# A change to a kernel

A Trainium2 kernel in raw Bass. Each change is traced through the code before it is run; then its result is given, and at the end why.

## The inputs

From the reference program:

~~~python
D_MODEL = 1024
BATCH = 1
SEQ = 256
DEPTH = 1
DEC_BATCH = 8
DEC_SEQ = 4
PAST_LEN = 2048
PAGE_SIZE = 128
ML_H = 4
ML_DK = 128
ML_DV = 128
ML_W = ML_H * ML_DV
MLSTM_CHUNK = 64
GD_H = 4
GD_DK = 128
GD_DV = 128
GD_W = GD_H * GD_DV
GD_CONV_CH = 2 * GD_H * GD_DK + GD_W
CONV_W = 4
GDN_CHUNK = 64
XA_H = 4
XA_DH = 128
XA_W = XA_H * XA_DH
MEM_LEN = 256
N_GROUPS = 4
EXPERTS_PER_GROUP = 4
N_EXPERTS = N_GROUPS * EXPERTS_PER_GROUP
TOP_K_IN_GROUP = 2
D_EXPERT = 512
EPS = 1e-6
IN_SIZES = (ML_H * ML_DK, ML_H * ML_DK, ML_W, ML_H, ML_H, ML_W,
            GD_CONV_CH, GD_H, GD_H, GD_W,
            XA_W,
            D_MODEL, D_MODEL, D_MODEL)
N_IN = sum(IN_SIZES)
kernel_name = 'hybrid_mlstm_gdn_memxattn_hmoe_step'
~~~

The reference program's inputs, by name, type and shape:

~~~text
x_prompt: float32 [1, 256, 1024]
x_sample: float32 [8, 4, 1024]
mem_prompt: float32 [1, 256, 1024]
cache_mem_k: float32 [1, 8, 256, 4, 128]
cache_mem_v: float32 [1, 8, 256, 4, 128]
state_mlstm_C: float32 [1, 8, 4, 128, 128]
state_mlstm_n: float32 [1, 8, 4, 128]
state_mlstm_m: float32 [1, 8, 4]
state_gdn_S: float32 [1, 8, 4, 128, 128]
state_gdn_conv: float32 [1, 8, 3, 1536]
norm_mix: float32 [1, 1024]
w_in: float32 [1, 1024, 7696]
b_igate: float32 [1, 4]
b_fgate: float32 [1, 4]
mlstm_norm: float32 [1, 512]
conv_w: float32 [1, 4, 1536]
a_log: float32 [1, 4]
dt_bias: float32 [1, 4]
gdn_norm: float32 [1, 128]
mem_norm: float32 [1, 1024]
w_mem_kv: float32 [1, 1024, 1024]
w_br_mlstm: float32 [1, 512, 1024]
w_br_gdn: float32 [1, 512, 1024]
w_br_xattn: float32 [1, 512, 1024]
w_out: float32 [1, 1024, 1024]
norm_ffn: float32 [1, 1024]
w_router_group: float32 [1, 1024, 4]
b_router_group: float32 [1, 4]
w_router_expert: float32 [1, 1024, 16]
b_router_expert: float32 [1, 16]
w_exp_gate: float32 [1, 16, 1024, 512]
w_exp_up: float32 [1, 16, 1024, 512]
w_exp_down: float32 [1, 16, 512, 1024]
final_norm: float32 [1024]
~~~

## The kernel

This version passes the check below. Parts that the changes do not touch are left out, as marked.

~~~python
from contextlib import ExitStack
import numpy as np
import concourse.bass as bass
from concourse import mybir
F32 = mybir.dt.float32
I32 = mybir.dt.int32
ALU = mybir.AluOpType
ACT = mybir.ActivationFunctionType
AX = mybir.AxisListType
D = 1024
KD = D // 128
SEQ, NB, DS = 256, 8, 4
# ... lines 13 to 15 left out
H, DH = 4, 128
# ... lines 17 to 25 left out
G, EG = 4, 4
E = G * EG
# ... lines 28 to 30 left out
RING, UNIT = 6, 4096
# ... lines 32 to 80 left out
def build(nc, a, out):
# ... lines 82 to 84 left out
    def sem(name):
        return ctx.enter_context(nc.semaphore(name))
    ring = sb("ring", 128, RING, UNIT)
    cst = sb("cst", 128, C_N)
    ones = sb("ones", 128, 128)
    hT = sb("hT", 128, KD, T)
    brT = [sb(f"brT{j}", 128, H, T) for j in range(3)]
    small = sb("small", 128, SMALL)
    arena = sb("arena", 128, ARENA)
    flag = ctx.enter_context(nc.sbuf_tensor("flag", [1, 1], I32))
    PS = ctx.enter_context(nc.psum_tensor("PS", [128, 8, 512], F32))
    ident = cst[:, C_ID:C_ID + 128]
    at = [0]
    def tiny(*shape):
        n = int(np.prod(shape[1:]))
        v = small[0:shape[0], at[0]:at[0] + n]
        at[0] += n
        assert at[0] <= SMALL
        if len(shape) == 3:
            v = v.rearrange("p (a b) -> p a b", b=shape[2])
        if len(shape) == 4:
            v = v.rearrange("p (a b c) -> p a b c", b=shape[2], c=shape[3])
        return v
    def place(start, *shape):
        n = int(np.prod(shape[1:]))
        assert start + n <= ARENA, (start, shape)
        v = arena[0:shape[0], start:start + n]
        if len(shape) == 3:
            v = v.rearrange("p (a b) -> p a b", b=shape[2])
        if len(shape) == 4:
            v = v.rearrange("p (a b c) -> p a b c", b=shape[2], c=shape[3])
        return v, start + n
    NV = 3 * KD + H + 1 + NB * H
    vecT = tiny(128, NV)
    tailT = tiny(128, NCT, HIST * (NB + 1))
    V_MIX, V_MEM, V_ML, V_GD, V_FFN = 0, KD, 2 * KD, 2 * KD + H, 2 * KD + H + 1
    V_N0 = V_FFN + KD
    cwT = tiny(128, NCT, NB * HIST + CW)
    ss = tiny(128, 5)
    rstd = tiny(128, 5)
    gffn = tiny(128, KD)
    bias4 = tiny(H, 5)
    brb = tiny(128, 20)
    m0 = tiny(H, NB)
    dec = tiny(128, H, NCH)
    gl = tiny(128, H, NCH)
    cols = tiny(128, 3, 8, H)
    hs4 = tiny(128, 12, H)
    nst = tiny(128, NB * H + H)
    rst = tiny(128, 3)
    negmax = tiny(128, H)
    psumx = tiny(128, H)
    COL_RS, COL_W, COL_IW, COL_EN, COL_G, COL_B, COL_EG, COL_KD = range(8)
# ... lines 138 to 143 stand in the diff
        return full[b], n + 1
    def bank_of(name):
        return PS[:, uses[name][0], :]
    def freed(name):
        return free[uses[name][0]]
    dve_step, act_step = sem("dve_step"), sem("act_step")
    steps = {"dve": 0, "act": 0}
    def dstep(ins):
        steps["dve"] += 1
        ins.then_inc(dve_step, 1)
        nc.vector.wait_ge(dve_step, steps["dve"])
    def astep(ins):
        steps["act"] += 1
        ins.then_inc(act_step, 1)
        nc.scalar.wait_ge(act_step, steps["act"])
    S = {}
    def sg(name):
        if name not in S:
            S[name] = sem(name)
        return S[name]
    def taken(name):
        b, n = uses[name]
        return free[b], n + 1
    def lv(t, k):
        return LEVELS * t + k
    def spare(start, *shape):
        n = int(np.prod(shape[1:]))
        assert start + n <= (RING - RING0) * UNIT
        v = ring[0:shape[0], RING0:RING, :].rearrange("p a b -> p (a b)")[:, start:start + n]
        if len(shape) == 3:
            v = v.rearrange("p (a b) -> p a b", b=shape[2])
        if len(shape) == 4:
            v = v.rearrange("p (a b c) -> p a b c", b=shape[2], c=shape[3])
        return v, start + n
    KT, p = place(0, 128, H, MEM)
    memv, p = place(p, 128, 2, W)
    A0 = p
    xin, p = place(5828, 128, 5, D)
    memT, p = place(p, 128, KD, MEM)
    junk, p = place(p, 128, D)
    wg, p = place(p, 128, KD, 16)
    vrow, p = place(p, NV, 128)
    crow, p = place(p, NB * HIST + CW, CCH)
    memk, p = place(p, 128, 2, W)
    cin, p = place(A0, 128, NCT, HIST + SEQ)
    cis, p = place(p, 128, NCT, NB * (HIST + DS))
    B0 = p
    q_t, p = place(p, 128, 3, W)
# ... lines 192 to 219 left out
    Cs, _ = spare((RING - RING0) * UNIT - H * NB * DA, 128, H, NB, DA)
# ... lines 221 to 226 left out
    mixT, _ = place(M0, 128, KD, T)
# ... lines 228 to 272 left out
    xrows = nc.dram_tensor("moe_in", (E * SLOTS, D), F32, kind="Internal").ap()
    zrows = nc.dram_tensor("moe_out", (E * SLOTS, D), F32, kind="Internal").ap()
# ... lines 275 to 279 left out
    hg, p = place(M0, 128, KD, 4 * SLOTS)
# ... lines 281 to 312 left out
    wr = tiny(128, KD, 20)
# ... lines 314 to 334 left out
    units.append(("kvK", cols_of(a["w_mem_kv"][0], 0)))
    units.append(("kvV", cols_of(a["w_mem_kv"][0], W)))
    for name, o in (("q", O_Q), ("k", O_K), ("v", O_V), ("mo", O_MO), ("g0", O_GQKV), ("g1", O_GQKV + W),
                    ("g2", O_GQKV + 2 * W), ("xq", O_XQ), ("gout", O_GOUT)):
        units.append((name, cols_of(w_in, o)))
    for kind, j, n in (("br", 0, 0), ("gate", 0, 0), ("gate", 0, 1), ("gate", 2, 0), ("br", 2, 0), ("gate", 2, 1),
                       ("gate", 1, 0), ("gate", 1, 1), ("br", 1, 0)):
        if kind == "br":
            w = a[("w_br_mlstm", "w_br_gdn", "w_br_xattn")[j]][0]
            units.append((("br", j), w.rearrange("(c p) n -> p c n", p=128)))
        else:
            units.append((("gate", j, n), cols_of(w_in, O_GATE + j * D + n * 512)))
    for n in range(2):
        units.append((("out", n), cols_of(a["w_out"][0], n * 512)))
    NU = len(units)
    unit_no = {name: n for n, (name, _) in enumerate(units)}
    unit_last = {}
    def unit_ready(name):
        n = unit_no[name]
        return ring_full[n % RING0], 16 * (n // RING0 + 1)
    def unit(name):
        return ring[:, unit_no[name] % RING0, :]
    GROUP = [("xT", j, (5, 6, 7, 5)[j]) for j in range(4)] + [("gu", e, e % 2) for e in range(4)]
    GROUP += [("aT", e, 2) for e in range(4)] + [("dn", j, 3 + j % 2) for j in range(4)]
    g_uses, g_count = {}, [0] * 8
    for kind, j, b in GROUP:
        g_uses[(kind, j)] = (b, g_count[b])
        g_count[b] += 1
    g_base = [0] * 8
    G_PAIRS = [("gu", 0), ("gu", 1), ("gu", 2), ("gu", 3), ("d", 0), ("d", 1)]
    Z_SIGNALS = (16 * G, 16 * (G - 1))
    PAIR_SLOTS = [6, 4, 2, 0]
    NPAIR = len(PAIR_SLOTS)
    slot_before = [max((n for n in range(NU) if n % RING0 == s_), default=-1) if s_ < RING0 else -1
                   for s_ in range(8)]
    def pair_no(kind, e, g):
        return 6 * g + G_PAIRS.index(("gu", e) if kind in "gu" else ("d", e // 2))
    def gslot(kind, e, g):
        return PAIR_SLOTS[pair_no(kind, e, g) % NPAIR] + ((kind == "u") if kind in "gu" else e % 2)
    def gunits(s_):
        if s_ < RING:
            return ring[:, s_:s_ + 2, :]
        return arena[:, 0:2 * PAIR_STEP].rearrange("p (a b) -> p a b", a=2)[:, :, 0:UNIT]
    def gunit(kind, e, g):
        s_ = gslot(kind, e, g)
        return ring[:, s_, :] if s_ < RING else arena[:, (s_ - RING) * PAIR_STEP:(s_ - RING) * PAIR_STEP + UNIT]
    def pair_rows(rows, pr_, g):
        r = SLOTS * (EG * g + 2 * pr_)
        return rows[r:r + 2 * SLOTS, :]
    def z_written(pr_, p, g):
        return sg(f"z_out{pr_}"), Z_SIGNALS[pr_] * p + 16 * g
    def gready(kind, e, p, g):
# ... lines 387 to 392 stand in the diff
    def gfilled(kind, j, p, g):
        b, n = g_order(kind, j, p, g)
        return full[b], n + 1
    def gtaken(kind, j, p, g):
        b, n = g_order(kind, j, p, g)
        return free[b], n
    def moved(kind, j, p, g):
        b, n = g_order(kind, j, p, g)
        return free[b], n + 1
    def gbank(kind, j):
        return PS[:, g_uses[(kind, j)][0], :]
    def gfull(kind, j):
        return full[g_uses[(kind, j)][0]]
    def gfree(kind, j):
        return free[g_uses[(kind, j)][0]]
    FILL = [[[0], [1], [2], [3], [4]], [[5], [6], [7], [], [8]], [[9], [], [10], [11], [], []]]
    PARTS = [(j, nn, t, x) for j in (0, 2) for nn in range(2) for t in range(3) for x in ((0, 1, 2) if t < 2 else (3,))]
    PART_AT = [{"raw": 2, "forms": 2, "KK": 1, "level": 1, "vn": 1, "hb": 1}] * 2 + \
        [{"raw": 2, "forms": 0, "KK": 1, "level": 1, "vn": 0, "hb": 1}]
    block = ctx.enter_context(nc.Block())
    @block.tensor
    def _(pe):
        def use(name, b):
            uses[name] = (b, count[b])
            if count[b]:
                pe.wait_ge(free[b], count[b])
            count[b] += 1
            return PS[:, b, :]
        def turn_rows(j, banks):
            n = NS if j == 2 else 128
            for hf, b in enumerate(banks):
                o = use(("xT", j, hf), b)
                for c in range(4):
                    ins = pe.transpose(o[:, c * n:(c + 1) * n],
                                       xin[0:n, j, 512 * hf + 128 * c:512 * hf + 128 * c + 128],
                                       ident[0:n, 0:n])
                ins.then_inc(full[b], 1)
        pe.wait_ge(sg("id_in"), 16)
        pe.wait_ge(sg("xin3"), 16)
        turn_rows(3, (0, 1))
        pe.wait_ge(sg("vrow_in"), 16 * 6)
        o = use("vec", 6)
        pe.transpose(o[:, 0:NV], vrow, ident[0:NV, 0:NV]).then_inc(full[6], 1)
        pe.wait_ge(sg("xin4"), 16)
        turn_rows(4, (2, 3))
        def samples(o, src, chunks, w, done):
            for k in range(chunks):
                for c in range(4):
                    ins = pe.matmul(o[NS * c:NS * c + NS, 0:128], src[:, k, SEQ:T], w(k)[:, 128 * c:128 * c + 128],
                                    start=(k == 0), stop=(k == chunks - 1))
            ins.then_inc(done, 1)
        def project(name, src, tiles, banks):
            pe.wait_ge(*unit_ready(name))
            for t, b in zip(tiles, banks):
                t0, n = TILES[t]
                o = use((name, t), b)
                if t == 2:
                    samples(o, src, KD, lambda k: unit(name)[:, 512 * k:512 * k + 512], full[b])
                    continue
                for k in range(KD):
                    ins = pe.matmul(o[0:n, :], src[:, k, t0:t0 + n], unit(name)[:, 512 * k:512 * k + 512],
                                    start=(k == 0), stop=(k == KD - 1))
# ... lines 455 to 458 left out
        for k in range(KD):
            if k % 2 == 0:
                pe.wait_ge(*(unit_ready("kvK") if k == 6 else (sg(f"kvK{k // 2}"), 16)))
            for t in range(2):
                ins = pe.matmul(oo[t], memT[:, k, 128 * t:128 * t + 128], unit("kvK")[:, 512 * k:512 * k + 512],
                                start=(k == 0), stop=(k == KD - 1))
                if k == KD - 1:
# ... lines 466 to 488 left out
        for k in range(KD):
            for j in range(4):
                ins = pe.matmul(o[32 * j:32 * j + 4, 0:T], wg[:, k, 4 * j:4 * j + 4], hT[:, k, :],
                                start=(k == 0), stop=(k == KD - 1))
# ... lines 493 to 517 left out
        def turn(name, b, src, n):
            o = use(name, b)
            for h in range(H):
                ins = pe.transpose(o[:, h * n:(h + 1) * n], src[:, 128 * h:128 * h + 128], ident[0:n, 0:n])
            ins.then_inc(full[b], 1)
        def fill(k):
# ... lines 524 to 528 left out
            for kk in range(KD):
                ins = pe.matmul(o[:, 0:T], unit(u)[:, 512 * kk + 128 * c:512 * kk + 128 * c + 128],
                                hT[:, kk, :], start=(kk == 0), stop=(kk == KD - 1))
# ... lines 532 to 711 left out
        def merge_part(j, nn, t, x):
# ... lines 713 to 721 left out
            if x < 2:
                for k in range(4 * x, 4 * x + 4):
                    ins = pe.matmul(PS[:, bg, :], hT[:, k, t0:t0 + n], wg_(k), start=(k == 0), stop=(k == KD - 1))
# ... lines 725 to 733 left out
            if x == 3:
                samples(PS[:, bg, :], hT, KD, wg_, full[bg])
# ... lines 736 to 763 left out
        for t, (t0, n) in enumerate(TILES):
# ... lines 765 to 809 left out
                    ins = pe.matmul(o[0:n, h * n:(h + 1) * n], Xm[0:n, h * n:(h + 1) * n],
                                    Um[0:n, h * n:(h + 1) * n], start=True, stop=True)
                ins.then_inc(full[1], 1)
                part_at(t, "level")
            pe.wait_ge(*taken(("YT", t, nl - 1)))
            pe.wait_ge(sg("gv"), t + 1)
            o = use(("wT", t), 3)
            for h in range(H):
                ins = pe.matmul(o[:, h * n:(h + 1) * n], kbg[0:n, 128 * h:128 * h + 128],
                                Um[0:n, h * n:(h + 1) * n], start=True, stop=True)
            ins.then_inc(full[3], 1)
            pe.wait_ge(*taken(("wT", t)))
            pe.wait_ge(*taken(("QK", t)))
            if t < 2:
                for c in range(2):
                    r = slice(L * c, L * c + L)
                    if t or c:
                        pe.wait_ge(*taken(("So", t, c - 1) if c else ("So", t - 1, 1)))
                    else:
                        pe.wait_ge(sg("S0"), 1)
                    o = use(("vn", t, c), 4)
                    for h in range(H):
                        hc = slice(h * n + L * c, h * n + L * c + L)
                        hv = slice(128 * h, 128 * h + 128)
                        pe.matmul(o[r, hv], Um[0:n, hc], raw[0:n, 2, hv], start=(h == 0), stop=False,
                                  skip_group_check=True)
                        ins = pe.matmul(o[r, hv], kbT[:, hc], Sp[:, hv], start=False, stop=(h == H - 1),
                                        skip_group_check=True)
                    ins.then_inc(full[4], 1)
                    part_at(t, "vn")
                    pe.wait_ge(*taken(("vn", t, c)))
                    o = use(("So", t, c), 0)
                    for h in range(H):
                        hv = slice(128 * h, 128 * h + 128)
                        ins = pe.matmul(o[:, hv], kd[r, hv], vn[r, hv], start=True, stop=True)
                    ins.then_inc(full[0], 1)
                    o = use(("go", t, c), 1)
                    for h in range(H):
                        hc = slice(h * n + L * c, h * n + L * c + L)
                        hv = slice(128 * h, 128 * h + 128)
                        pe.matmul(o[r, hv], qdT[:, hc], Sp[:, hv], start=(h == 0), stop=False,
                                  skip_group_check=True)
                        ins = pe.matmul(o[r, hv], QKT[r, hc], vn[r, hv], start=False, stop=(h == H - 1),
                                        skip_group_check=True)
                    ins.then_inc(full[1], 1)
            else:
                hc = [slice(h * n, (h + 1) * n) for h in range(H)]
                hv = [slice(128 * h, 128 * h + 128) for h in range(H)]
# ... lines 858 to 865 stand in the diff
                              skip_group_check=True)
                for b in range(NB):
                    for h in range(H):
                        ins = pe.matmul(o[hp[h], 0:DH], nwm[:, h, b, :], Ss[h][:, b, :], start=False,
                                        stop=(b == NB - 1), skip_group_check=True)
                ins.then_inc(full[4], 1)
                o = use("go2", 1)
                for b in range(NB):
                    for h in range(H):
                        pe.matmul(o[hp[h], 0:DH], qdm[:, h, b, :], Ss[h][:, b, :], start=(b == 0), stop=False,
                                  skip_group_check=True)
                pe.wait_ge(*taken("vn2"))
                for h in range(H):
                    ins = pe.matmul(o[hp[h], 0:DH], QKT[0:n, hc[h]], vns[:, hv[h]], start=False, stop=True,
                                    skip_group_check=True)
                ins.then_inc(full[1], 1)
            part_at(t, "hb")
            if t < 2:
                turn_raw(t + 1)
            else:
                merge_part(1, 0, 1, 0)
                states_out(0)
                merge_part(1, 0, 1, 1)
            pe.wait_ge(sg("hb"), t + 1)
            turn(("hbT", t), 4, kb[0:n, :], n)
        while parts_done[0] < len(PARTS):
            merge_part(*PARTS[parts_done[0]])
            parts_done[0] += 1
        pe.wait_ge(*taken(("hbT", 2)))
        def turn_mixed(t, hf):
            pe.wait_ge(sg("mixed"), 3 * hf + t + 1)
            t0, n = TILES[t]
            o = use(("mixT", t, hf), hf)
            if t == 2:
                pe.transpose(o[:, 0:128], mixs[:, hf, :], ident).then_inc(full[hf], 1)
                return
            for c in range(4):
                ins = pe.transpose(o[:, c * n:(c + 1) * n],
                                   mixed[0:n, t, 512 * hf + 128 * c:512 * hf + 128 * c + 128],
                                   ident[0:n, 0:n])
            ins.then_inc(full[hf], 1)
        for nn in range(2):
            for t in range(3):
                for x in ((0, 1, 2) if nn else (2,)) if t < 2 else (3,):
                    merge_part(1, nn, t, x)
                if nn == 0:
                    states_out(t + 1)
                if nn == 1:
# ... lines 914 to 926 left out
        def logits(t):
            t0, n = TILES[t]
            for k in range(KD):
                if k % 4 == 0:
                    pe.wait_ge(*taken(("x2T", t, k // 4)))
                ins = pe.matmul(lg[0:n, 20 * t:20 * t + 20], x2T[:, k, t0:t0 + n], wr[:, k, :],
                                start=(k == 0), stop=(k == KD - 1))
# ... lines 934 to 973 left out
        def pick_rows(pr_):
            pe.wait_ge(sg("h2p"), 3)
            pe.wait_ge(sg("pick"), pr_ + 1)
            for hf in range(2):
                pe.wait_ge(*gtaken("xT", 2 * pr_ + hf, 0, 0))
                o = gbank("xT", 2 * pr_ + hf)
                for c in range(4):
                    for t, (t0, n) in enumerate(TILES):
                        ins = pe.matmul(o[:, 128 * c:128 * c + 128],
                                        h2p[0:n, t, 512 * hf + 128 * c:512 * hf + 128 * c + 128],
                                        pick[pr_][0:n, t, :], start=(t == 0), stop=(t == 2))
                ins.then_inc(gfull("xT", 2 * pr_ + hf), 1)
        def turn_slots(pr_, p, g):
            if g == 0 and isinstance(p, int) and pr_ < FIRST_PAIRS:
                pick_rows(pr_)
                return
            pe.wait_ge(*((sg(f"xg{pr_}"), 16 * (3 * p + g)) if g else
                         (sg(f"xf{pr_}"), 16 * (p + (pr_ >= FIRST_PAIRS)))))
            for hf in range(2):
                pe.wait_ge(*gtaken("xT", 2 * pr_ + hf, p, g))
                o = gbank("xT", 2 * pr_ + hf)
                for c in range(4):
                    ins = pe.transpose(o[:, 128 * c:128 * c + 128],
                                       xg[pr_][:, 512 * hf + 128 * c:512 * hf + 128 * c + 128], ident)
                ins.then_inc(gfull("xT", 2 * pr_ + hf), 1)
        def group(p, g):
            if g == 0:
                turn_slots(0, p, 0)
            for e in range(EG):
                gate_up(e, p, g)
                if e == 1 and g == 0:
                    turn_slots(1, p, 0)
                if e == 1 and g < G - 1:
                    turn_slots(0, p, g + 1)
                if e == 2:
                    turn_act(0, p, g)
                    turn_act(1, p, g)
                if e == 3 and g < G - 1:
                    turn_slots(1, p, g + 1)
            turn_act(2, p, g)
            down(0, p, g)
            turn_act(3, p, g)
            down(1, p, g)
        def gate_up(e, p, g):
            pe.wait_ge(*gready("g", e, p, g))
            pe.wait_ge(*gready("u", e, p, g))
            pe.wait_ge(*gtaken("gu", e, p, g))
            o = gbank("gu", e)
            w = gunits(gslot("g", e, g))
# ... lines 1023 to 1028 stand in the diff
                                    start=(k == 0), stop=(k == KD - 1))
            ins.then_inc(gfull("gu", e), 1)
        def turn_act(e, p, g):
            pe.wait_ge(sg("act"), (4 * p + g) * 4 + (e + 1))
            pe.wait_ge(*gtaken("aT", e, p, g))
            o = gbank("aT", e)
            for c in range(2):
                ins = pe.transpose(o[:, 128 * c:128 * c + 128], actb[:, e % 2, 128 * c:128 * c + 128], ident)
            ins.then_inc(gfull("aT", e), 1)
# ... lines 1038 to 1059 stand in the diff
        most = pe.value_load(flag[0:1, 0:1], min_val=0, max_val=T)
        with pe.If(most > SLOTS):
            with pe.Fori(1, PASSES) as p:
                for g in range(G):
                    group(p, g)
    @block.sync
    def _(sp):
        def load_unit(n, name, src):
            sp.dma_start(unit(name).rearrange("p (c n) -> p c n", c=src.shape[1]), src) \
                .then_inc(ring_full[n % RING0], 16)
        sp.dma_start(ident, a["table"][:, C_ID:C_ID + 128]).then_inc(sg("id_in"), 16)
        for j in (3, 4):
            sp.dma_start(xin[:, j, :], a["mem_prompt"][0, 128 * (j - 3):128 * (j - 2), :]).then_inc(sg(f"xin{j}"), 16)
        r = 0
        for x, n in ((a["norm_mix"][0], KD), (a["mem_norm"][0], KD), (a["mlstm_norm"][0], H),
                     (a["gdn_norm"][0], 1), (a["norm_ffn"][0], KD)):
            sp.dma_start(vrow[r:r + n, :], x.rearrange("(r c) -> r c", c=128)).then_inc(sg("vrow_in"), 16)
            r += n
        sp.dma_start(vrow[r:r + NB * H, :],
                     a["state_mlstm_n"][0].rearrange("b h k -> (b h) k")).then_inc(sg("vrow_in"), 16)
        for k in range(0, KD, 2):
            sp.dma_start(unit("kvK")[:, 512 * k:512 * k + 1024].rearrange("p (c n) -> p c n", c=2),
                         units[0][1][:, k:k + 2, :]).then_inc(ring_full[0] if k == 6 else sg(f"kvK{k // 2}"), 16)
        for j, (t0, n) in enumerate(TILES):
            x = a["x_prompt"][0, t0:t0 + n, :] if j < 2 else a["x_sample"].rearrange("b s d -> (b s) d")
            sp.dma_start(xin[0:n, j, :], x).then_inc(sg(f"xin{j}"), 16)
        load_unit(1, *units[1])
        sp.dma_start(cst[:, C_NEGP:C_N], a["table"][:, C_NEGP:C_N]).then_inc(sg("cst_in"), 16)
        sp.dma_start(wg[:, :, 0:8], w_in[:, O_IF:O_IF + 8].rearrange("(c p) n -> p c n", p=128)) \
            .then_inc(sg("wg_in"), 16)
        sp.dma_start(wg[:, :, 8:16], w_in[:, O_GAB:O_GAB + 8].rearrange("(c p) n -> p c n", p=128)) \
            .then_inc(sg("wg_in"), 16)
        zrow = a["table"][:, C_Z:C_Z + D].unsqueeze(1)
        def last_reader(q, p):
            g, j = divmod(q, 6)
            kind, e = G_PAIRS[j]
            return gfilled("gu", e, p, g) if kind == "gu" else gfilled("dn", 2 * e + 1, p, g)
        def load_pair(q, p):
            first = isinstance(p, int)
            g, j = divmod(q, 6)
# ... lines 1100 to 1106 stand in the diff
                sp.wait_ge(sg("Ss_out"), 16 * H)
            elif s_ == 6:
                sp.wait_ge(*filled(("hbT", 2)))
                sp.wait_ge(sg("kv_out"), 32)
# ... lines 1111 to 1127 stand in the diff
                    sp.dma_start(xg[pr_], pair_rows(xrows, pr_, 0)).then_inc(sg(f"xf{pr_}"), 16)
            if q == 6 * G - 1:
                for ex in (2, 3):
                    src = a["w_exp_down"][0, EG * g + ex].rearrange("(c p) n -> p c n", p=128)
                    dst = gunit("d", ex, g).rearrange("p (c n) -> p c n", c=4)
                    sp.dma_start(dst[:, :, 512:1024], src[:, :, 512:1024]) \
                        .then_inc(ring_full[gslot("d", ex, g)], 16)
        def load_pairs(p):
            for q in range(1 if isinstance(p, int) else 0, 6 * G):
                load_pair(q, p)
            for nn in range(2):
                sp.wait_ge(*moved("dn", 2 + nn, p, G - 1))
                sp.dma_start(pair_rows(zrows, 1, G - 1)[:, 512 * nn:512 * nn + 512],
                             outp[1][:, 512 * nn:512 * nn + 512]).then_inc(sg("z_last"), 16)
        for n, (name, src) in enumerate(units[2:], 2):
            if n == NU - 1:
                load_pair(0, 0)
            if n >= RING0:
                sp.wait_ge(*filled(unit_last[units[n - RING0][0]]))
            load_unit(n, name, src)
            if unit_no["gout"] <= n < unit_no["gout"] + 2:
                r = 512 * (n - unit_no["gout"])
                sp.dma_start(xrows[r:r + 512, :].rearrange("(p c) n -> p c n", p=128), bc(zrow, 128, 4, D)) \
                    .then_inc(sg("zeroed"), 16)
        load_pairs(0)
        sp.wait_ge(sg("flag"), 1)
        most = sp.value_load(flag[0:1, 0:1], min_val=0, max_val=T)
        with sp.If(most > SLOTS):
            with sp.Fori(1, PASSES) as p:
                sp.wait_ge(sg("added"), p)
                load_pairs(p)
        for i, t in enumerate(LAST_ORDER):
            t0, n = TILES[t]
            y = out["y_prompt"][0, t0:t0 + n, :] if t < 2 else out["y_sample"].rearrange("b s d -> (b s) d")
            sp.wait_ge(sg("y"), i + 1)
            sp.dma_start(y, x2[0:n, t, :]).then_inc(sg("y_out"), 16)
        sp.wait_ge(sg("y_out"), 48)
    @block.gpsimd
    def _(pool):
        small_in = sg("small_in")
        for dst, src in ((bias4[:, 0:1], a["b_igate"][0]), (bias4[:, 1:2], a["b_fgate"][0]),
                         (bias4[:, 2:3], a["dt_bias"][0]), (bias4[:, 3:4], a["a_log"][0])):
            pool.dma_start(dst, src.rearrange("(n a) -> n a", a=1)).then_inc(small_in, 16)
        pool.dma_start(brb[:, 0:G], a["b_router_group"][0].partition_broadcast(128)).then_inc(small_in, 16)
        pool.dma_start(brb[:, G:20], a["b_router_expert"][0].partition_broadcast(128)).then_inc(small_in, 16)
        pool.dma_start(rset, a["table"][0:H, C_RST:C_RST + T]).then_inc(small_in, 16)
        pool.dma_start(m0, a["state_mlstm_m"][0].rearrange("b h -> h b"), allow_slow_non_contiguous=True) \
            .then_inc(small_in, 16)
        pool.dma_start(gffn, a["norm_ffn"][0].rearrange("(p c) -> p c", c=KD)).then_inc(small_in, 16)
# ... lines 1177 to 1184 left out
            pool.dma_start(out["mem_k"][0, 0, 128 * m:128 * m + 128].rearrange("m h d -> m (h d)"),
                           memk[:, m, :]).then_inc(sg("memk_out"), 16)
            pool.wait_ge(*taken(("kvV", m)))
            pool.dma_start(out["mem_v"][0, 0, 128 * m:128 * m + 128].rearrange("m h d -> m (h d)"),
                           memv[:, m, :]).then_inc(sg("kv_out"), 16)
        pool.dma_start(wr[:, :, 0:G], a["w_router_group"][0].rearrange("(c p) n -> p c n", p=128)) \
            .then_inc(sg("wr_in"), 16)
        pool.dma_start(wr[:, :, G:20], a["w_router_expert"][0].rearrange("(c p) n -> p c n", p=128)) \
            .then_inc(sg("wr_in"), 16)
        pool.wait_ge(sg("rows"), 1)
        pool.dma_start(out["m_p"][0].rearrange("b h -> h b"), ROW_M[:, SEQ - 1:SEQ],
                        allow_slow_non_contiguous=True) \
            .then_inc(sg("m_out"), 16)
        pool.dma_start(out["m_s"][0].rearrange("b h -> h b"), ROW_M[:, SEQ + DS - 1:T:DS],
                        allow_slow_non_contiguous=True) \
            .then_inc(sg("m_out"), 16)
        for h in range(H):
            pool.dma_start(Cs[:, h, :, 0:DH], a["state_mlstm_C"][0, :, h].rearrange("b k v -> k b v")) \
                .then_inc(sg("Cs_in"), 16)
        pool.wait_ge(sg("Cp"), 1)
        pool.dma_start(out["C_p"][0, 0].rearrange("h k v -> k h v"), Cp[:, :, 0:DH]).then_inc(sg("Cp_out"), 16)
        for h in range(H):
            pool.wait_ge(sg("Cs"), h + 1)
            pool.dma_start(out["C_s"][0, :, h].rearrange("b k v -> k b v"), Cs[:, h, :, 0:DH]) \
                .then_inc(sg("Cs_out"), 16)
        pool.wait_ge(*taken("nT"))
        pool.dma_start(out["n_s"][0].rearrange("b h k -> (b h) k"), nrow[0:NB * H, :]).then_inc(sg("n_out"), 16)
        pool.dma_start(out["n_p"][0, 0], nrow[NB * H:NB * H + H, :]).then_inc(sg("n_out"), 16)
        pool.wait_ge(*taken(("tail", 2)))
        pool.dma_start(out["conv_p"][0, 0], tails[0:HIST, :]).then_inc(sg("tail_out"), 16)
        pool.dma_start(out["conv_s"][0].rearrange("b s c -> (b s) c"), tails[HIST:, :]).then_inc(sg("tail_out"), 16)
        pool.wait_ge(sg("Cs_out"), 16 * H)
        pool.wait_ge(sg("Cp_out"), 16)
        pool.wait_ge(*filled(("haT", 2)))
        for b in range(NB):
            if b >= 2:
                pool.wait_ge(*filled(("KbT", b - 2, 1)))
            pool.dma_start(Kb[b % 2], a["cache_mem_k"][0, b].rearrange("(c p) h d -> p c (h d)", p=128)) \
                .then_inc(sg(f"Kb{b % 2}"), 16)
            for v in range(4) if b == 1 else ():
                pool.dma_start(Vb[v], a["cache_mem_v"][0, v].rearrange("(c p) h d -> p c (h d)", p=128)) \
                    .then_inc(sg(f"Vb{v}"), 16)
        for b in range(4, NB):
            pool.wait_ge(sg("V_read"), b - 3)
            pool.dma_start(Vb[b % 4], a["cache_mem_v"][0, b].rearrange("(c p) h d -> p c (h d)", p=128)) \
                .then_inc(sg(f"Vb{b % 4}"), 16)
        pool.wait_ge(*filled("hcs"))
        for h in range(H):
# ... lines 1233 to 1239 stand in the diff
        pool.wait_ge(sg("Sp_out"), 16)
        pool.wait_ge(*filled(("hbT", 2)))
        for t, (t0, n) in enumerate(TILES):
            x = a["x_prompt"][0, t0:t0 + n, :] if t < 2 else a["x_sample"].rearrange("b s d -> (b s) d")
            pool.dma_start(x2[0:n, t, :], x).then_inc(sg("x2_in"), 16)
        for h in range(H):
            pool.wait_ge(sg("Ssd"), h + 1)
            pool.dma_start(out["S_s"][0, :, h].rearrange("b k v -> k b v"), Ss[h]).then_inc(sg("Ss_out"), 16)
        pool.dma_start(gfin, a["final_norm"].partition_broadcast(128)).then_inc(sg("gfin_in"), 16)
        ticks = [0]
        def waited(p):
            if not isinstance(p, int):
                pool.wait_ge(sg("tick"), POOL_TICKS * (p - 1) + (ticks[0] + 1))
                pool.tensor_tensor(tick, ident[0:1, 0:1], ident[0:1, 0:1], ALU.mult).then_inc(sg("tick"), 1)
                ticks[0] += 1
        def scatter_rows():
            for t, (t0, n) in enumerate(TILES):
                for k in range(2):
                    pool.indirect_dma_start(xrows, bass.IndirectOffsetOnAxis(sid[0:n, 2 * t + k:2 * t + k + 1], 0),
                                            h2p[0:n, t, :], None, bounds_check=E * SLOTS - 1, oob_is_err=False) \
                        .then_inc(sg("x_out"), 16)
        def gather_rows(signal):
            for t in LAST_ORDER:
                n = TILES[t][1]
                for k in range(2):
                    pool.indirect_dma_start(gat[0:n, t, k, :], None, zrows,
                                            bass.IndirectOffsetOnAxis(sid[0:n, 2 * t + k:2 * t + k + 1], 0),
                                            bounds_check=E * SLOTS - 1, oob_is_err=False) \
                        .then_inc(sg(f"{signal}{t}"), 16)
        def read_slots(pr_, p, g):
            waited(p)
            pool.dma_start(xg[pr_], pair_rows(xrows, pr_, g)).then_inc(sg(f"xg{pr_}"), 16)
        def slots_group(p, g):
            if g == 0:
                pool.wait_ge(sg("x_out"), 96 * (p + 1))
                for pr_ in range(2):
                    pool.wait_ge(*gfilled("xT", 2 * pr_ + 1, p, 0))
                    read_slots(pr_, p, 1)
            for pr_ in range(2):
                if g + 2 < G:
                    pool.wait_ge(*gfilled("xT", 2 * pr_ + 1, p, g + 1))
                    read_slots(pr_, p, g + 2)
            for pr_ in range(2):
                if (g, pr_) == (G - 1, 1):
                    continue
                for nn in range(2):
                    pool.wait_ge(*moved("dn", 2 * pr_ + nn, p, g))
                waited(p)
                pool.dma_start(pair_rows(zrows, pr_, g), outp[pr_]).then_inc(sg(f"z_out{pr_}"), 16)
            if g == G - 1:
# ... lines 1290 to 1298 left out
        for g in range(G):
# ... lines 1300 to 1302 left out
        with pool.If(most > SLOTS):
            with pool.Fori(1, PASSES) as p:
# ... lines 1305 to 1308 left out
                for g in range(G):
# ... lines 1310 to 1316 left out
    def _(act):
# ... lines 1318 to 1355 left out
        run(ROW_E, ROW_E, ACT.Ln, bias=1.0).then_inc(sg("rowL"), 1)
# ... lines 1357 to 1361 left out
        run(STK_EN, ROW_M, ACT.Exp, scale=-1.0)
# ... lines 1363 to 1541 left out
        for nn in range(2):
# ... lines 1543 to 1552 left out
        for i, t in enumerate((0, 2, 1)):
# ... lines 1554 to 1558 left out
            act.mul(h2p[0:n, t, :].rearrange("p (c f) -> p f c", c=KD), x2[0:n, t, :].rearrange("p (f c) -> p f c", c=KD),
# ... lines 1560 to 1565 left out
        def group(p, g):
# ... lines 1567 to 1571 left out
            def act_out(e):
                act.wait_ge(*gfilled("aT", e, p, g))
                if g or not isinstance(p, int):
                    act.wait_ge(*gfilled("dn", 2 * (e // 2) + 1, p, g - 1))
                run(actT[e], gbank("aT", e)[:, 0:256], ACT.Copy).then_inc(gfree("aT", e), 1)
            def down_out(pr_):
                act.wait_ge(*gfilled("dn", 2 * pr_, p, g))
                if g or not isinstance(p, int):
                    act.wait_ge(*z_written(pr_, p, g))
                run(outp[pr_][:, 0:512], gbank("dn", 2 * pr_), ACT.Copy).then_inc(gfree("dn", 2 * pr_), 1)
# ... lines 1582 to 1590 left out
        for g in range(G):
# ... lines 1592 to 1594 left out
        with act.If(most > SLOTS):
            with act.Fori(1, PASSES) as p:
                for g in range(G):
# ... lines 1598 to 1603 left out
    def _(dve):
# ... lines 1605 to 1613 left out
        for j in (3, 4, 0, 1, 2):
# ... lines 1615 to 1619 left out
            for hf in range(2):
                g0 = (V_MEM if j > 2 else V_MIX) + 4 * hf
                dst = memT[:, 4 * hf:4 * hf + 4, 128 * (j - 3):128 * (j - 2)] if j > 2 else \
                    hT[:, 4 * hf:4 * hf + 4, TILES[j][0]:TILES[j][0] + n]
                dve.wait_ge(*filled(("xT", j, hf)))
                tt(dst, bank_of(("xT", j, hf))[:, 0:4 * n].rearrange("p (c l) -> p c l", c=4),
# ... lines 1626 to 1697 left out
        for t, (t0, n) in enumerate(TILES):
            for j, name in enumerate(("cols", "dec")):
                src = bank_of(name)[0:n, 128 * t:128 * t + 128].rearrange("p (q f) -> p q f", f=32)[:, :, 0:H]
                ins = cp(cols[0:n, t, 4 * j:4 * j + 4, :], src)
# ... lines 1702 to 1901 left out
        def merge_out(j, nn, t):
# ... lines 1903 to 1908 left out
            dst = mx if j == 0 else s
            stt(dst, s, 1.0, o, ALU.add, ALU.mult).then_inc(freed(("mb", j, nn, t)), 1)
# ... lines 1911 to 1942 left out
        for t, (t0, n) in enumerate(TILES):
# ... lines 1944 to 2030 left out
            else:
# ... lines 2032 to 2034 left out
                for dst, src in ((qdm, qdT), (nwm, kbT)):
                    ins = tt(dst, bc(src[:, 0:H * n].rearrange("p (h l) -> p h l", h=H).unsqueeze(2), 128, H, NB, n),
# ... lines 2037 to 2060 left out
        for nn in range(2):
# ... lines 2062 to 2091 left out
        for t, nn in OUT_ORDER[0:4]:
# ... lines 2093 to 2117 left out
        best(oh, LG[:, :, 0:G], rt1[:, 0, :])
        tt(rtmp, LG[:, :, 0:G], w4(rt1[:, 0, :]), ALU.subtract).then_inc(sg("lge"), 1)
        le = LG[:, :, G:20].rearrange("p t (g e) -> p t g e", g=G)
        lesel = rkm[:, :, 0:4]
        by_group = lambda x: x.rearrange("p t (g e) -> p t g e", g=G)
        chosen = bc(oh.unsqueeze(3), 128, 3, G, EG)
        dstep(tt(by_group(le4), le, chosen, ALU.mult))
        dstep(dve.tensor_reduce(lesel, le4.rearrange("p t (g e) -> p t e g", g=G), AX.X, ALU.add))
# ... lines 2126 to 2130 left out
        tt(by_group(msk), bc(oh2.unsqueeze(2), 128, 3, G, EG), chosen, ALU.mult).then_inc(sg("msk"), 1)
        for k, o in enumerate((oh1, oh3)):
            ins = tt(sel[:, :, k, :].rearrange("p t (g e) -> p t g e", g=G), bc(o.unsqueeze(2), 128, 3, G, EG), chosen,
# ... lines 2134 to 2161 left out
        for pr_ in range(FIRST_PAIRS):
# ... lines 2163 to 2201 left out
        def group(p, g):
# ... lines 2203 to 2205 left out
            for e in range(EG):
# ... lines 2207 to 2218 left out
                if e % 2 and g < G - 1:
                    slots_out(e // 2, p, g + 1)
            for pr_ in range(2):
                dve.wait_ge(*gfilled("dn", 2 * pr_ + 1, p, g))
                if g or not isinstance(p, int):
                    dve.wait_ge(*z_written(pr_, p, g))
                cp(outp[pr_][:, 512:1024], gbank("dn", 2 * pr_ + 1)).then_inc(gfree("dn", 2 * pr_ + 1), 1)
        for g in range(G):
# ... lines 2227 to 2229 left out
        with dve.If(most > SLOTS):
            with dve.Fori(1, PASSES) as p:
# ... lines 2232 to 2243 left out
                for g in range(G):
# ... lines 2245 to 2264 left out
def kernel(**inputs):
# ... lines 2266 to 2269 left out
    for name in inputs:
        x = np.ascontiguousarray(inputs[name])
        arrays[f"in_{name}"] = x
        a[name] = nc.dram_tensor(f"in_{name}", x.shape, mybir.dt.from_np(x.dtype), kind="ExternalInput").ap()
    arrays["in_table"] = constants()
    a["table"] = nc.dram_tensor("in_table", (128, C_ALL), F32, kind="ExternalInput").ap()
    for name, shape in _OUTS:
        out[name] = nc.dram_tensor(f"out_{name}", shape, F32, kind="ExternalOutput").ap()
# ... lines 2278 to 2280 left out
~~~

## The check

Each version is built for the chip and then run in the instruction-level simulator with its race detector on. The run must end, and the outputs must be finite and agree with the reference within bounds. A version can fail by a data race, a semaphore race, a deadlock, NaN or inf, wrong values, a read of memory that it has not written, or a refusal by the build. The simulator fills memory that was never written with NaN and refuses most reads of bytes that still belong to an earlier tile. The race detector takes semaphore waits and drains, with what follows from them, as order. Queue order serves between TensorE's matmuls and transposes, except in the row-tile case below; on another engine it does not order a compute instruction's write after an earlier compute instruction's read, whatever the distance. It also counts as data races, when nothing orders them, two engines on one PSUM bank and 32-partition quadrant, reads included; two matmuls from different row tiles of one tiling mode into one bank and quadrant; and two Pool instructions in which different Q7 cores both read or both write the same 16 partitions, the cores being counted from each operand's start partition. A wait on an engine's compute instruction covers its earlier compute instructions. Most reads of SBUF or PSUM bytes last written under another tensor's name are refused, padding included.

## Change 1, to the kernel above

~~~diff
--- before.py
+++ after.py
@@ -138,6 +138,7 @@
     full = [sem(f"full{b}") for b in range(8)]
     free = [sem(f"free{b}") for b in range(8)]
     ring_full = [sem(f"ring_full{s}") for s in range(RING + 2)]
+    ring_rest = [sem(f"ring_rest{s}") for s in range(0, RING + 2, 2)]
     uses, count = {}, [0] * 8
     def filled(name):
         b, n = uses[name]
@@ -387,6 +388,12 @@
         s_ = gslot(kind, e, g)
         before = slot_before[s_] // RING0 + 1
         return ring_full[s_], p * (16 * 6 * G // NPAIR) + 16 * (before + pair_no(kind, e, g) // NPAIR + 1)
+    def grest(kind, e, p, g):
+        s_ = gslot(kind, e, g)
+        return ring_rest[s_ // 2], p * (32 * REST[s_]) + 32 * (pair_no(kind, e, g) // NPAIR + 1)
+    REST = {s_ + x: 6 * G // NPAIR - (s_ == PAIR_SLOTS[-1]) for s_ in PAIR_SLOTS for x in range(2)}
+    def half_read(q, p):
+        return sg("half_read"), (6 * G - 1) * p + (q + 1)
     def g_order(kind, j, p, g):
         b, n = g_uses[(kind, j)]
         return b, (4 * p + g) * g_count[b] + (g_base[b] + n)
@@ -858,8 +865,7 @@
                 hp = [slice(NS * h, NS * h + NS) for h in range(H)]
                 merge_part(1, 0, 0, 1)
                 pe.wait_ge(sg("nwm"), 1)
-                for h in range(H):
-                    pe.wait_ge(sg(f"Ss_in{h}"), 16)
+                pe.wait_ge(sg("Ss_in"), 16 * H)
                 o = use("vn2", 4)
                 for h in range(H):
                     pe.matmul(o[hp[h], 0:DH], Um[0:n, hc[h]], raw[0:n, 2, hv[h]], start=True, stop=False,
@@ -1023,6 +1029,9 @@
             for k in range(KD):
                 if e % 2 == 0 and k % 4 == 0:
                     pe.wait_ge(*moved("xT", e + k // 4, p, g))
+                if k == KD // 2:
+                    ins.then_inc(sg("half_read"), 1)
+                    pe.wait_ge(*grest("g", e, p, g))
                 for hf in range(2):
                     ins = pe.matmul(o[64 * hf:64 * hf + 64, :], hg[:, k, 64 * e:64 * e + 64],
                                     w[:, :, 512 * k + 256 * hf:512 * k + 256 * hf + 256],
@@ -1038,22 +1047,36 @@
         def down(pr_, p, g):
             for e in (2 * pr_, 2 * pr_ + 1):
                 pe.wait_ge(*moved("aT", e, p, g))
-            for nn in range(2):
-                if (g, pr_, nn) == (G - 1, 1, 0):
-                    pe.wait_ge(sg("d_half"), 32 * (p + 1))
-                else:
-                    for x in range(2):
-                        pe.wait_ge(*gready("d", 2 * pr_ + x, p, g))
-                pe.wait_ge(*gtaken("dn", 2 * pr_ + nn, p, g))
+            def products(nn, chunks):
                 o = gbank("dn", 2 * pr_ + nn)
-                for c in range(4):
+                for c in chunks:
                     hf, cc = c // 2, c % 2
                     for x in range(2):
                         w = gunit("d", 2 * pr_ + x, g)[:, D * c + 512 * nn:D * c + 512 * nn + 512]
                         ins = pe.matmul(o[64 * x:64 * x + 64, :],
                                         actT[2 * pr_ + x][:, 128 * cc + 64 * hf:128 * cc + 64 * hf + 64], w,
                                         start=(c == 0), stop=(c == 3))
-                ins.then_inc(gfull("dn", 2 * pr_ + nn), 1)
+                return ins
+            if (g, pr_) == (G - 1, 1):
+                for nn in range(2):
+                    if nn == 0:
+                        pe.wait_ge(sg("d_half"), 32 * (p + 1))
+                    else:
+                        for x in range(2):
+                            pe.wait_ge(*gready("d", 2 + x, p, g))
+                    pe.wait_ge(*gtaken("dn", 2 + nn, p, g))
+                    ins = products(nn, range(4))
+                    ins.then_inc(gfull("dn", 2 + nn), 1)
+                return
+            for x in range(2):
+                pe.wait_ge(*gready("d", 2 * pr_ + x, p, g))
+            for nn in range(2):
+                pe.wait_ge(*gtaken("dn", 2 * pr_ + nn, p, g))
+                ins = products(nn, (0, 1))
+            ins.then_inc(sg("half_read"), 1)
+            pe.wait_ge(*grest("d", 2 * pr_, p, g))
+            for nn in range(2):
+                products(nn, (2, 3)).then_inc(gfull("dn", 2 * pr_ + nn), 1)
         for g in range(G):
             group(0, g)
         pe.wait_ge(sg("flag"), 1)
@@ -1100,7 +1123,7 @@
             kind, e = G_PAIRS[j]
             s_ = PAIR_SLOTS[q % NPAIR]
             if q >= NPAIR:
-                sp.wait_ge(*last_reader(q - NPAIR, p))
+                sp.wait_ge(*half_read(q - NPAIR, p))
             elif not first:
                 sp.wait_ge(*last_reader(q - NPAIR + 6 * G, p - 1))
             elif s_ == 4:
@@ -1111,17 +1134,24 @@
             else:
                 for x in (s_, s_ + 1):
                     sp.wait_ge(*filled(unit_last[units[slot_before[x]][0]]))
+            rest = []
             for kd_, ex in ((("g", e), ("u", e)) if kind == "gu" else (("d", 2 * e), ("d", 2 * e + 1))):
                 w = a[{"g": "w_exp_gate", "u": "w_exp_up", "d": "w_exp_down"}[kd_]][0, EG * g + ex]
                 if kd_ == "d":
                     src = w.rearrange("(c p) n -> p c n", p=128)
                 else:
                     src = w.rearrange("(p c) n -> p c n", p=128)
-                dst = gunit(kd_, ex, g).rearrange("p (c n) -> p c n", c=4 if kd_ == "d" else 8)
+                c = 4 if kd_ == "d" else 8
+                dst = gunit(kd_, ex, g).rearrange("p (c n) -> p c n", c=c)
                 if q == 6 * G - 1:
                     sp.dma_start(dst[:, :, 0:512], src[:, :, 0:512]).then_inc(sg("d_half"), 16)
                 else:
-                    sp.dma_start(dst, src).then_inc(ring_full[gslot(kd_, ex, g)], 16)
+                    sp.dma_start(dst[:, 0:c // 2, :], src[:, 0:c // 2, :]).then_inc(ring_full[gslot(kd_, ex, g)], 16)
+                    rest.append((kd_, ex, dst[:, c // 2:, :], src[:, c // 2:, :]))
+            if q >= NPAIR:
+                sp.wait_ge(*last_reader(q - NPAIR, p))
+            for kd_, ex, dst, src in rest:
+                sp.dma_start(dst, src).then_inc(ring_rest[gslot(kd_, ex, g) // 2], 16)
             if q == NPAIR - 1:
                 sp.wait_ge(sg("x_out"), 96 * (p + 1))
                 for pr_ in range(FIRST_PAIRS if first else 0, 2):
@@ -1233,7 +1263,7 @@
             if h == 2:
                 pool.wait_ge(*filled(("raw", 2, 2)))
             pool.dma_start(Ss[h], a["state_gdn_S"][0, :, h].rearrange("b k v -> k b v")) \
-                .then_inc(sg(f"Ss_in{h}"), 16)
+                .then_inc(sg("Ss_in"), 16)
         pool.wait_ge(sg("Spout"), 1)
         pool.dma_start(out["S_p"][0, 0].rearrange("h k v -> k h v"),
                        Sp.rearrange("p (h v) -> p h v", h=H)).then_inc(sg("Sp_out"), 16)
~~~

### Trace

1. Hunks in order.
- Four semaphores `ring_rest{0,2,4,6}` are added, one per pair of slots.
- `grest`, `REST` and `half_read` are added: thresholds on `ring_rest` and on a new semaphore `half_read`.
- In the t == 2 GDN branch, PE replaces four waits on `Ss_in{h}` by one wait on `Ss_in` for 64.
- `gate_up` puts an increment of `half_read` on the k = 3 matmul and waits for `grest` before k = 4.
- `down` is split. Pair 1 of group 3 keeps its column halves; every other pair does chunks 0,1 for both banks, increments `half_read`, waits for `grest`, then does chunks 2,3.
- `load_pair` now waits for `half_read(q - NPAIR, p)` first. It issues the first half-chunks, then waits for `last_reader`, then issues the rest.
- Pool's four `Ss[h]` loads increment `Ss_in`.

2. `Ss_in`. Four Pool DMAs add 16 each, and PE waits for 64, the full total, so no partial sum can meet it. The same four loads were waited for before. Whether a left-out line still names `Ss_in0` cannot be seen; no printed one does.

3. Space and names. Five semaphores come and three go, so growth is two. The total cannot be formed from the printed lines. `REST` is read only when `grest` is called, after it is bound. With NPAIR = 4 and G = 4, `6 * G // NPAIR` is 6; slots 0,1 get 5 and the others 6.

4. Counts of `ring_rest`. The pair number is q = 6g + j. Slots 6,7 serve q = 0,4,8,12,16,20; slots 0,1 serve q = 3,7,11,15,19,23. Since q = 23 sends nothing to `rest`, slots 0,1 get five rounds of 32 per pass. For q = 0 the threshold is 32, for q = 11 it is 96, for q = 19 it is 160. In pass 1, q = 3 wants 160 + 32. All agree. Could a later round fill an earlier count? The rest of q + 4 is issued after `last_reader(q)`, which lies behind PE's `grest` wait for q. That closes it.

5. Counts of `half_read`. PE order inside a group is gu 0,1,2,3, d 0, d 1, matching q. The pair q = 23 returns before the increment, so a pass has 23, and `(6 * G - 1) * p + (q + 1)` matches. The largest pair waited for is 19, value 20 in pass 0. All increments are on TensorE matmuls, which complete in program order, as the Trainium skill's TensorE page says.

6. `ring_full`. A normal pair adds 16 per slot with its first half. The first half of q + 4 follows `half_read(q)`, and that matmul stands behind PE's `gready` waits for q. Rounds do not mix. The q = 23 pair adds its 16 through the 512:1024 columns at the end of `load_pair`, as before.

7. Halves in `gate_up`. A slot is 4096 columns as 8 chunks of 512. The first DMA writes 0:2048; k = 0..3 reads `512 * k` up to 2047; k = 4..7 reads 2048:4096. Is the increment on the right matmul? At k = 4, `ins` is still k = 3, hf = 1, since only a possible wait lies between. That matches for slots whose next first half also writes only 0:2048.

8. Halves in `down`. Chunks are 1024 wide, so the first DMA writes columns 0:2048 and chunks 0,1 read exactly these for both nn. The increment is on the last nn = 1 matmul. Groups stand open in banks 3 and 4 at once, each with start at c = 0 and stop at c = 3. The x halves write partitions 0-63 and 64-127, in different quadrants, so no start clears another sum. Both `gtaken` waits come before writes, and ACT and DVE read only after `gfull`. `actT` is rewritten after `gfilled("dn", 2*(e//2)+1)`, still the last product of the pair.

9. Waiting cycles. For q = 4, SP waits for `half_read` 1; PE reaches it with the first halves of q = 0 alone. PE then needs the rest of q = 0, already issued. SP then waits for the last reader of q = 0, which needs nothing later. The same shape holds at q = 12 on q = 8. At q = 3 the rest is issued before the `x_out` wait. No cycle shows.

10. The last pair, q = 23: g = 3, j = 5, slots 0,1. Its predecessor is q = 19: g = 3, j = 1, which is gate_up of e = 1 in the same slots. SP does:
 `sp.wait_ge(*half_read(q - NPAIR, p))`, value 20 in pass 0,
 then at once `sp.dma_start(dst[:, :, 0:512], src[:, :, 0:512])` for both experts.
Here dst has c = 4 chunks of 1024, and the slice takes all four. It writes columns 0:512, 1024:1536, 2048:2560 and 3072:3584. Are the last two free when `half_read` reaches 20? That value comes from the k = 3 matmul of q = 19. PE still has k = 4..7, and k = 4 reads 2048:2560 while k = 6 reads 3072:3584.

11. Can another wait order these? The `last_reader(19)` wait stands after this DMA in the same call. The call before it, q = 22, waits for `half_read(18)` and `last_reader(18)`: e = 0 of group 3, before q = 19 on PE. The branch `q == NPAIR - 1` is not taken. Nothing printed orders the two `d_half` DMAs behind k = 4..7 of q = 19.

12. A second conflict is in the same place. The rest DMA of q = 19 writes 2048:4096 of slots 0,1 and PE waits for it only after the k = 3 matmul. The `half_read` value therefore says nothing about its landing. The DMA page of the Trainium skill states that two DMAs are ordered only by a completion semaphore, not by their queue. So the `d_half` writes may also overlap that write. Before the change, the wait ahead of these DMAs was `last_reader(19)`, which covered both.

13. Does it run in the ordinary path? Yes: pass 0 calls `load_pairs(0)` with q up to 23, with no condition. The missing order exists on every schedule, even if timing happened to keep the values right.

14. Weighing. The counts, banks and half layouts close. The column-halved load of q = 23 cuts across the row-halved release, giving an unordered SBUF write against TensorE reads and against an earlier DMA write. Wrong values could follow, but the race detector meets the missing order itself. The forecast is a data race in ring slots 0,1 in the last group.

Verdict before the run: it fails with a data race (chance of passing: 4 in 100).

### Result

The version failed with a data race.

~~~text
RaceCondition: Single-core race (core 0)
WRITE(ring) without proper synchronization with prior op WRITE(ring) that updates ring_rest0 to 144, but this WRITE only waited on ring_rest0 >= 128. Both are SDMA packets (numbered per (queue, engine) ring, over the whole run, in the order their producers registered them): prior is packets on HWDGE queue of SP (qSPDynamicHW) engines 0,1,2,3,4,5,6,7,8,9,10,11,12,13,14,15 (#120 on engine 0); current is packets on HWDGE queue of SP (qSPDynamicHW) engines 0,1,2,3,4,5,6,7,8,9,10,11,12,13,14,15 (#134 on engine 0): same ring (engine 0), but no packet from #120 up to (not including) #134 carries DMB  [cut]
Prior Instruction I-4399 :  SP DMACopy wait:S[full1]>=51 out=[dt.float32@ring_set+2048:[[24576, 128], [1, 2048]]] in=[dt.float32@in_w_exp_gate_set+6817792:[[4096, 128], [1, 2048]]] queue=qSPDynamicHW mode=Copy oob_is_err=True cce_op=AluOpType.bypass single_packet=False ant_dge_precooked=True  update:S[ring_rest0]+=16
Current Instruction I-4420 :  SP DMACopy wait:S[half_read]>=20 out=[dt.float32@ring_set:[[24576, 128], [1024, 4], [1, 512]]] in=[dt.float32@in_w_exp_down_set+7340032:[[1024, 128], [131072, 4], [1, 512]]] queue=qSPDynamicHW mode=Copy oob_is_err=True cce_op=AluOpType.bypass single_packet=False ant_dge_precooked=True  update:S[d_half]+=16
~~~

## Trying a fix

Step 12 found this. I-4420, expert 14's `d_half` load, waits only for `half_read` 20; I-4399, expert 13's gate rest, raises `ring_rest0` to 144. For q = 23 alone, `last_reader(19)` must come first: it covers this write and step 10's reads.

~~~diff
--- before.py
+++ after.py
@@ -1124,5 +1124,5 @@
             s_ = PAIR_SLOTS[q % NPAIR]
             if q >= NPAIR:
-                sp.wait_ge(*half_read(q - NPAIR, p))
+                sp.wait_ge(*(last_reader if q == 6 * G - 1 else half_read)(q - NPAIR, p))
             elif not first:
                 sp.wait_ge(*last_reader(q - NPAIR + 6 * G, p - 1))
~~~

The last product of q = 19 follows PE's `grest` wait for both rest loads and all reads of slots 0,1, so the column-halved writes become ordered. The repeated wait later in the call is harmless, and no count moves. No cycle arises, because q = 19 is fully issued by then. Other pairs keep the early half release. The remaining risk is a second fault in the last pair or at the end of the kernel, beyond where the run stopped. Chance of passing: 92 in 100.

The patched version passed the check.

The pass confirms the forecast: with `last_reader(19)` ahead of the `d_half` loads, no second fault showed; the patched version was not run on a chip. The patch cures the fault. Pair q = 23 gives up its early half release, which it did not have before the change; the other pairs keep theirs. Moving the later `last_reader` wait ahead of the loads of q = 23 would serve too.

## Why change 1 failed

The rule: an early release frees only the bytes that its readers have finished with, and only where every earlier write to those bytes has landed. `half_read` frees columns 0:2048 of a slot; the column-halved load also writes beyond them. By the Trainium skill's DMA page, a DMA's write is not ordered after an earlier DMA's write on the same queue without a completion wait. Before the change, `last_reader(19)` stood ahead of this load and protected it. A chip is exposed too: a late write could spoil the down weights, and PE could read them as up or gate weights.

The trace in hindsight. The forecast was right. Steps 10 to 12 decided it, and step 12 named the very pair reported. Step 3 is false in "Five semaphores come and three go": six names come (four `ring_rest`, `half_read`, `Ss_in`) and four go (`Ss_in0` to `Ss_in3`); the growth of two stands. The conflict of step 10 with the reads of k = 4 and k = 6 is not in the message; the patched version removes it by the same wait. Step 2 rested partly on left-out lines; the patched version's pass settles that doubt for the simulator.

To carry over. When a buffer's release is split into parts, compare the bytes every later load writes, a specially sliced last one included, with the bytes the early signal frees. Where a load writes beyond them, check that its wait also follows the remaining reads of those bytes and the landing of every earlier DMA that wrote them.
